# A change to a kernel

A Trainium2 kernel in Tile for eight cores. Each change is traced through the code before it is run; then its result is given, and at the end why.

## The inputs

From the reference program:

~~~python
D_MODEL = 1024
BATCH = 1
SEQ = 512
DEPTH = 1
CTX_LEN = 256
GRID_W = 64
GLA_HEADS = 4
GLA_DK = 128
GLA_DV = 256
GLA_RANK = 16
GLA_TAU = 16.0
GLA_CHUNK = 64
GLA_QK = GLA_HEADS * GLA_DK
GLA_V = GLA_HEADS * GLA_DV
RET_HEADS = 4
RET_DK = 128
RET_DV = 256
RET_CHUNK = 128
RET_QK = RET_HEADS * RET_DK
RET_V = RET_HEADS * RET_DV
ROPE_BASE = 10000.0
N_GROUPS = 4
EXPERTS_PER_GROUP = 8
N_EXPERTS = N_GROUPS * EXPERTS_PER_GROUP
TOP_K = 2
EXPERT_FF = 256
MOE_BLOCK = 128
NORM_EPS = 1e-6
IN_SPLITS = (GLA_QK, GLA_QK, GLA_V, GLA_V, GLA_RANK, GLA_RANK,
             RET_QK, RET_QK, RET_V, RET_V, D_MODEL, D_MODEL)
IN_WIDTH = sum(IN_SPLITS)
kernel_name = 'hybrid_gla_retention_hmoe_dit_block'
_drawn_inputs = setup_float32
def setup_float32(seed: int = 0) -> dict:
    key = jax.random.key(0)
    ks = jax.random.split(key, 24)
    def nrm(k, shape, scale):
        return jax.random.normal(k, shape, jnp.float32) * scale
    D = D_MODEL
    return {
        'x': nrm(ks[0], (BATCH, SEQ, D), 1.0),
        'c': nrm(ks[1], (BATCH, D), 1.0),
        'ctx': nrm(ks[2], (BATCH, CTX_LEN, D), 1.0),
        'c_ctx': nrm(ks[3], (D,), 1.0),
        'w_ada': nrm(ks[4], (DEPTH, D, 6 * D), D ** -0.5),
        'b_ada': nrm(ks[5], (DEPTH, 6 * D), 0.02),
        'norm_mix': 1.0 + nrm(ks[6], (DEPTH, D), 0.05),
        'norm_ffn': 1.0 + nrm(ks[7], (DEPTH, D), 0.05),
        'w_in': nrm(ks[8], (DEPTH, D, IN_WIDTH), D ** -0.5),
        'gla_lr_w': nrm(ks[9], (DEPTH, 2, GLA_RANK, GLA_QK), GLA_RANK ** -0.5),
        'gla_lr_b': nrm(ks[10], (DEPTH, 2, GLA_QK), 0.1),
        'gla_norm': 1.0 + nrm(ks[11], (DEPTH, GLA_DV), 0.05),
        'w_branch_gla': nrm(ks[12], (DEPTH, GLA_V, D), GLA_V ** -0.5),
        'w_branch_ret': nrm(ks[13], (DEPTH, RET_V, D), RET_V ** -0.5),
        'w_out': nrm(ks[14], (DEPTH, D, D), D ** -0.5),
        'w_router_group': nrm(ks[15], (DEPTH, D, N_GROUPS), D ** -0.5),
        'b_router_group': nrm(ks[16], (DEPTH, N_GROUPS), 0.01),
        'w_router_expert': nrm(ks[17], (DEPTH, D, N_EXPERTS), D ** -0.5),
        'b_router_expert': nrm(ks[18], (DEPTH, N_EXPERTS), 0.01),
        'w_expert_gate': nrm(ks[19], (DEPTH, N_EXPERTS, D, EXPERT_FF), D ** -0.5),
        'w_expert_up': nrm(ks[20], (DEPTH, N_EXPERTS, D, EXPERT_FF), D ** -0.5),
        'w_expert_down': nrm(ks[21], (DEPTH, N_EXPERTS, EXPERT_FF, D), EXPERT_FF ** -0.5),
        'norm_final': 1.0 + nrm(ks[22], (D,), 0.05),
    }
def setup_float32(seed=0):
    import zlib
    import numpy as np
    out = dict(_drawn_inputs(seed))
    spreads = {}
    factors = {'b_router_group': 5.789, 'b_router_expert': 2.854, 'gla_lr_b': 2.741}
    for name, (base, spread) in spreads.items():
        noise = np.random.default_rng([zlib.crc32(name.encode()), seed]).standard_normal(out[name].shape)
        drawn = base * np.exp(spread * noise) if base else spread * noise
        out[name] = __import__('jax').numpy.asarray(drawn.astype(out[name].dtype))
    for name, factor in factors.items():
        out[name] = (out[name] * factor).astype(out[name].dtype)
    return out
def setup_inputs():
    return {k: jnp.asarray(v).astype(jnp.bfloat16) for k, v in setup_float32(0).items()}
~~~

## The kernel

This version passes the check below. Parts that the changes do not touch are left out, as marked.

~~~python
import math
from contextlib import ExitStack
import ml_dtypes
import numpy as np
import concourse.bass as bass
from concourse import mybir
BF = mybir.dt.bfloat16
F32 = mybir.dt.float32
U16 = mybir.dt.uint16
F16 = mybir.dt.float16
ACT = mybir.ActivationFunctionType
ALU = mybir.AluOpType
AX = mybir.AxisListType
GROUPS = [list(range(8))]
EPS = 1e-6
def input_shard_spec():
    return {}
def _tables():
    p = np.arange(128)
    f = np.zeros((128, 320), np.float32)
    f[:, 0:128] = np.eye(128)
    same = (p[:, None] // 64 == p[None, :] // 64) & (p[:, None] % 32 == p[None, :] % 32)
    f[:, 128:256] = same / 1024.0
    f[:, 256:320] = (p[:, None] // 64 * 32 + p[:, None] % 32 == p[None, 0:64]) / 1024.0
    b = np.zeros((128, 1412), np.float32)
    b[:, 0:128] = np.eye(128)
    perm = np.zeros((128, 128))
    for m in range(128):
        if m % 64 < 32:
            perm[m + 32, m] = -1.0
        else:
            perm[m - 32, m] = 1.0
    b[:, 128:256] = perm
    b[:, 256:384] = p[:, None] < p[None, :]
    b[:, 384:512] = p[None, :] < p[:, None]
    for m in range(128):
        b[m // 32 % 2, 1156 + m] = 1.0
        b[2 + m // 32 % 2, 1284 + m] = 1.0
    b[0:32, 512:640] = p[0:32, None] == p[None, :] % 32
    for v in range(4):
        for m in range(128):
            o = 4 * v + 2 * (m // 32 % 2)
            b[o:o + 2, 640 + v * 128 + m] = 1.0
    for c in range(4):
        b[4 + 2 * c:6 + 2 * c, 1152 + c] = 1.0
    rope = np.zeros((2, 128, 2, 512), np.float32)
    rope[0, :, 0, :] = 1.0
    t = np.arange(512)
    inv = 10000.0 ** (-np.arange(32, dtype=np.float32) / 32)
    for m in range(128):
        pos = (t // 64) if m < 64 else (t % 64)
        ang = pos.astype(np.float32) * inv[m % 32]
        rope[1, m, 0, :] = np.cos(ang)
        rope[1, m, 1, :] = np.sin(ang)
    core = np.zeros((8, 128, 4), np.float32)
    for r in range(8):
        h = r % 4
        if r < 4:
            core[r, :, 0] = 1.0
        else:
            core[r, :, 1] = 1.0
            for d, base in enumerate((-5.0, -5.5)):
                lg = math.log1p(-(2.0 ** (base - h))) * 16.0
                core[r, :, 2 + d] = lg - math.log(-math.expm1(lg))
    io = np.zeros((128, 516), np.float16)
    io[:, 0:512] = np.arange(1, 513)
    io[:, 512:516] = 1 + 128 * np.arange(4)
    return f, b.astype(ml_dtypes.bfloat16), rope.astype(ml_dtypes.bfloat16), core, io
def kernel(tc, ins, outs):
    nc = tc.nc
    with ExitStack() as es:
        _body(tc, nc, ins, outs, es)
def _body(tc, nc, ins, outs, es):
    V, A, P, T, S = nc.vector, nc.scalar, nc.gpsimd, nc.tensor, nc.sync
    keep = es.enter_context(tc.sbuf_pool(name="keep", bufs=1))
    work = es.enter_context(tc.sbuf_pool(name="wk", bufs=2))
    psum = es.enter_context(tc.psum_pool(name="ps", bufs=1))
    cnt = [0]
    SHARE = {
        "x": "m8a", "wa2": "m8a", "weu1": "m8a",
        "hT": "m8b", "H2": "m8b", "R": "m8b", "wvg": "m8c", "wed0": "m8c",
        "oT0": "m8d", "xg": "m8d", "F": "m8d", "oT1": "m8e", "GG": "m8e",
        "wo0": "m8f", "Y": "m8f", "wo1": "m8g", "part": "m8g",
        "xc": "m4a", "sgate": "m4a", "wa1": "m4b", "wm": "m4b", "th": "m4c", "St": "m4c",
        "w_k": "m2a", "hl": "m2a", "w_q": "m2b", "h2": "m2b", "rope": "m2c", "hf": "m2c", "vl": "m2d", "h2T": "m2d", "dg4": "m2d",
        "AT": "m1a", "h2b": "m1a", "lrl": "m1f", "a2h": "m2a", "of": "m1b", "pkc": "m1b", "dg2": "m1b", "shb": "m2c", "lr512": "m1g", "osrc1": "m1g", "lr256": "m1h", "osrc2": "m1h", "oS1": "m1d", "nr4": "m1d", "dum": "m1c", "ysrc": "m1c",
    }
    WTAG = {"da": ("f512", 5), "dm": ("f512", 5), "xx": ("f512", 5), "r0": ("f512", 5), "ru": ("f512", 5), "a2": ("f512", 5),
            "nj": ("sqj", 2), "sqj": ("sqj", 2), "yg": ("f256", 3), "sil": ("f256", 3), "nb": ("f256", 3)}
    def sb(shape, dt=BF, name=None):
        cnt[0] += 1
        n = name or f"t{cnt[0]}"
        return keep.tile(shape, dt, name=n, tag=SHARE.get(n, n))
    kp = sb
    def wk(shape, dt=BF, tag="w"):
        cnt[0] += 1
        tg, bufs = WTAG.get(tag, (tag, 2))
        return work.tile(shape, dt, name=f"{tag}{cnt[0]}", tag=tg, bufs=bufs)
    def ps(shape, dt=F32, tag="ch"):
        cnt[0] += 1
        return psum.tile(shape, dt, name=f"ps{cnt[0]}", tag=tag, bufs={"ch": 4, "kq": 2, "pj": 2}[tag])
    SYNC = mybir.DependencyInfo(mybir.DependencyClass.Sync, mybir.DependencyReason.DATA)
    ORDER = mybir.DependencyInfo(mybir.DependencyClass.NoSync, mybir.DependencyReason.DATA)
    def after(inst, *deps, kind=SYNC):
        for d in deps:
            tc.add_manual_dep(inst.ins, d.ins.name, kind)
        return inst
    chain = []
    def load(out, in_, *deps, lag=4):
        d = S.dma_start(out=out, in_=in_)
        if len(chain) >= lag:
            after(d, chain[-lag])
        after(d, *deps)
        chain.append(d)
        if pend:
            after(S.dma_start(out=pend[0][0], in_=pend[0][1]), d, kind=ORDER)
            pend.pop(0)
        return d
    pend = []
    A.preload_act_table_set("natural_log_exp_and_others")
# ... lines 121 to 129 left out
    A.dma_start(out=ct[:, 0], in_=ins["c"][0].rearrange("(p k) -> p k", k=8))
    A.dma_start(out=ct[:, 1], in_=ins["c_ctx"][:].rearrange("(p k) -> p k", k=8))
    cb = kp([128, 1412], name="cb")
    A.dma_start(out=cb[:, 0:128], in_=d_b[:, 0:128])
    ident = cb[:, 0:128]
    dum = kp([128, 512], name="dum")
    P.memset(dum[:], 0.0)
    def warm(n, *deps):
        p = ps([128, 512], tag="pj")
        for _ in range(n):
            after(T.matmul(p[:], lhsT=dum[:, 0:128], rhs=dum[:], start=True, stop=True), *deps, kind=ORDER)
# ... lines 141 to 152 left out
    x = sb([128, 4, 1024], name="x")
    def xload(i, n=1):
        return S.dma_start(out=x[:, i:i + n], in_=ins["x"][0, i * 128:(i + n) * 128].rearrange("(t p) d -> p t d", p=128))
    xload(0)
# ... lines 157 to 164 left out
    P.memset(eps[:], EPS)
    def rsqrt_a(out, in_, n, scale=1.0):
        t = wk([128, n], F32, tag=f"rs{n}")
        A.activation(out=t[:], in_=in_, func=ACT.Ln, bias=eps[:], scale=scale)
        return A.activation(out=out, in_=t[:], func=ACT.Exp, scale=-0.5)
    def rsqrt(out, in_, n, scale=None):
        t = wk([128, n], F32, tag=f"rs{n}")
        if scale is None:
            V.tensor_scalar(out=t[:], in0=in_, scalar1=EPS, scalar2=None, op0=ALU.add)
        else:
            V.tensor_scalar(out=t[:], in0=in_, scalar1=scale, scalar2=EPS, op0=ALU.mult, op1=ALU.add)
        P.tensor_tensor(out=out, in0=t[:], in1=mhalf[:, 0:n], op=ALU.pow)
    def exchange(dst, src, pat, kind, sizes=None):
        with tc.collective(replica_groups=GROUPS, shared_outs=[dst], sems=1) as cc:
            (recv,) = cc.sems
            n = cc.remote_dma_broadcast_einops(dst, src, remote_sem=recv, **{kind: pat}, **({"sizes": sizes} if sizes else {}))
            cc.wait_inc(recv, n, acquire=[dst])
    ctf = ct[:].rearrange("p a b -> p (a b)")
    ec = sb([128, 16], F32, name="ec")
    A.activation(out=ec[:], in_=ctf, func=ACT.Exp, scale=-1.0)
    V.tensor_scalar(out=ec[:], in0=ec[:], scalar1=1.0, scalar2=None, op0=ALU.add)
    V.reciprocal(ec[:], ec[:])
    scf = sb([128, 2, 8], F32, name="scf")
    V.tensor_tensor(out=scf[:].rearrange("p a b -> p (a b)"), in0=ec[:], in1=ctf, op=ALU.mult)
    sct = sb([128, 4, 8], name="sct")
    V.tensor_copy(sct[:, 0:2], scf[:])
    V.tensor_tensor(out=sct[:, 2:4], in0=scf[:], in1=sct[:, 0:2], op=ALU.subtract)
# ... lines 192 to 200 left out
    V.tensor_tensor(out=a1[:], in0=pa[:, :, 0:2], in1=bt[:].unsqueeze(2).to_broadcast([128, 2, 2]), op=ALU.add)
# ... lines 202 to 211 left out
    ami = V.scalar_tensor_tensor(out=am[:], in0=g16[:, 8:16, :], scalar=1.0, in1=vt[:, 0:8].unsqueeze(2).to_broadcast([128, 8, 2]), op0=ALU.add, op1=ALU.mult)
    def small(out, in_, *deps):
        return after(S.dma_start(out=out, in_=in_), *(deps or (ami,)))
    chain.append(after(xload(2, 2), a1i))
    def wcols(off, n, dst):
        load(dst, w_in[:, bass.ds(off, n)].rearrange("(k p) c -> p k c", p=128), ami)
    wlr = sb([128, 8, 32], name="wlr")
# ... lines 219 to 234 left out
    def build_h(tiles, cc, hT, eng):
# ... lines 236 to 250 left out
        W = nt * 128
# ... lines 252 to 254 left out
                    ptp = ps([128, 2, W], tag=("kq", "pj", "ch", "ch")[k // 2])
                pt = ptp[:, k % 2]
            else:
                pt = ps([128, W], tag=("kq", "pj", "ch", "ch")[k % 4])[:]
# ... lines 259 to 270 left out
    for j in range(2):
        load(wa2[:, 4 * j:4 * j + 4], w_ada[:, bass.ds(2048 + pid * 512, 512)].rearrange("(p k) c -> p k c", k=8)[:, 4 * j:4 * j + 4])
    def late_small(out, in_):
        pend.append((out, in_))
    ba2 = sb([2, 512], name="ba2")
# ... lines 276 to 290 left out
    nr4 = kp([4, 512], name="nr4")
# ... lines 292 to 295 left out
    io = kp([128, 516], F16, name="io")
# ... lines 297 to 304 left out
    for j in range(4):
        load(wo[j // 2][:, 2 * (j % 2):2 * (j % 2) + 2, :], ins["w_out"][0, j * 256:j * 256 + 256].rearrange("(k p) c -> p k c", p=128))
    def expert_load(nm, dst, e):
        load(dst, ins[nm][0, bass.ds(pid + 8 * e, 1)].rearrange("o (k p) c -> p (o k) c", p=128))
    weg = sb([128, 4, 8, 256], name="weg")
    weu = [sb([128, 2, 8, 256], name="weu0"), None]
    wed = [None, sb([128, 2, 2, 1024], name="wed1")]
# ... lines 312 to 320 left out
    V.tensor_scalar(out=gwm[:], in0=pgw[:], scalar1=isg, scalar2=None, op0=ALU.mult)
    bz = sb([128, 2], F32, name="bz")
    V.scalar_tensor_tensor(out=bz[:], in0=vt[:, 8:10], scalar=isg, in1=core[:, 2:4], op0=ALU.mult, op1=ALU.add)
    gn = sb([128, 2], F32, name="gn")
    V.tensor_scalar(out=gn[:], in0=vt[:, 10:12], scalar1=isg, scalar2=isr, op0=ALU.mult, op1=ALU.add)
    def projT(w, h, W, m=128, dep=None, tag="pj"):
        p = ps([m, W], tag=tag)
        for k in range(8):
            mm = T.matmul(p[:], lhsT=w[:, k, :], rhs=h[:, k, :], start=k == 0, stop=k == 7)
            if dep is not None:
                after(mm, dep, kind=ORDER)
        return p
    Eall = [sb([128, 6, 2], F32), sb([128, 6, 2], F32)]
    last_exp = []
    def low_rank(h, W):
        plr = ps([128, W], tag="pj")
        for k in range(2):
            for g in range(4):
                T.matmul(plr[32 * g:32 * g + 32, :], lhsT=wlr[:, 2 * g + k, :], rhs=h[:, 2 * g + k, :], start=k == 0, stop=k == 1)
        lr = sb([128, W], name=f"lr{W}")
        A.copy(lr[:], plr[:])
        return lr
    def decays(lr, W, need_q, at, d):
        n = W // 128
        out = []
# ... lines 346 to 375 left out
    lrl = low_rank(hT, 512)
    lrc = low_rank(hTc, 256)
    dl, dc = [], []
    for d in range(2):
        dl.append(decays(lrl, 512, True, (2, 0), d))
        dc.append(decays(lrc, 256, False, (0, 4), d))
    def ktrans(kk, n, eng):
        p = ps([128, n, 128], BF)
        for i in range(n):
            T.transpose(p[:, i], kk[:, i * 128:i * 128 + 128], ident)
        t = sb([128, n, 128])
        if eng == 0:
            A.copy(t[:], p[:])
        else:
            V.tensor_copy(t[:], p[:])
        return t
    def rope_apply(w, scale):
        p = projT(w, hT, 512, tag="kq")
        t = wk([128, 512], BF, tag="rt")
        A.activation(out=t[:], in_=p[:], func=ACT.Copy)
        r0 = wk([128, 512], F32, tag="r0")
        V.scalar_tensor_tensor(out=r0[:], in0=p[:], scalar=scale, in1=rope[:, 0], op0=ALU.mult, op1=ALU.mult)
        pp = ps([128, 512])
        T.matmul(pp[:], lhsT=cb[:, 128:256], rhs=t[:], start=True, stop=True)
        u = wk([128, 512], F32, tag="ru")
        V.scalar_tensor_tensor(out=u[:], in0=pp[:], scalar=scale, in1=rope[:, 1], op0=ALU.mult, op1=ALU.mult)
        r = sb([128, 512], F32)
        P.tensor_tensor(out=r[:], in0=r0[:], in1=u[:], op=ALU.add)
        return r
    kr = rope_apply(wk_, 1.0)
    qr = rope_apply(wq, 128.0 ** -0.5)
    pa2 = ps([2, 512])
    for k in range(8):
        T.matmul(pa2[:], lhsT=sct[:, 0:3:2, k], rhs=wa2[:, k, :], start=k == 0, stop=False)
    T.matmul(pa2[:], lhsT=cb[0:2, 0:2], rhs=ba2[:], start=False, stop=True)
    a2h = wk([2, 1024], tag="sqj")
    A.copy(a2h[:, 0:512], pa2[:])
    V.tensor_tensor(out=a2h[:, 512:1024], in0=pa2[:], in1=a2h[:, 0:512], op=ALU.subtract)
    a2g = sb([16, 1024], name="a2g")
    exchange(a2g[:], a2h[:], "R p f -> S (R p) f", "repeat")
    weu[1] = sb([128, 2, 8, 256], name="weu1")
    for e in range(2):
        expert_load("w_expert_up", weu[1][:, e], e + 2)
    pk_ = projT(wk_, hTc, 256)
    pk = sb([128, 256], F32, name="pkc")
    A.copy(pk[:], pk_[:])
    kc = []
    for d in range(2):
        t = sb([128, 256])
        V.tensor_tensor(out=t[:], in0=pk[:], in1=dc[d]["ek"][:], op=ALU.mult)
        kc.append(t)
    vc = sb([128, 2, 256], name="vc")
    pvc = ps([128, 2, 256], tag="pj")
    for t in range(2):
        for k in range(8):
            T.matmul(pvc[:, t], lhsT=hTc[:, k, t * 128:t * 128 + 128], rhs=wvg[:, k, 0:256], start=k == 0, stop=k == 7)
    A.copy(vc[:], pvc[:])
    kcT = [ktrans(kc[d], 2, 0) for d in range(2)]
    kk, qq = [], []
    for d in range(2):
        t = sb([128, 512])
        V.tensor_tensor(out=t[:], in0=kr[:], in1=dl[d]["ek"][:], op=ALU.mult)
        kk.append(t)
    for d in range(2):
        t = sb([128, 512])
        P.tensor_tensor(out=t[:], in0=qr[:], in1=dl[d]["eq"][:], op=ALU.mult)
        qq.append(t)
    klT = [ktrans(kk[d], 4, 0) for d in range(2)]
    vl = sb([128, 4, 256], name="vl")
    sgate = sb([128, 4, 256], F32, name="sgate")
    for t in range(2):
        p = ps([128, 2, 256], tag="pj")
        for b in range(2):
            for k in range(8):
                T.matmul(p[:, b], lhsT=hT[:, k, (2 * t + b) * 128:(2 * t + b) * 128 + 128], rhs=wvg[:, k, 0:256], start=k == 0, stop=k == 7)
        A.copy(vl[:, 2 * t:2 * t + 2], p[:])
    Dst = []
    for d in range(2):
        dd = sb([128, 5], F32)
        ef = Eall[d][:].rearrange("p n c -> p (n c)")
        V.tensor_tensor(out=dd[:], in0=ef[:, 1:10:2], in1=ef[:, 2:12:2], op=ALU.mult)
        Dst.append(dd)
    Sin = [{}, {}]
    prev = [None, None]
    for n in range(5):
        for d in range(2):
            pos_ = n if d == 0 else 5 - n
            if d == 0:
                kT, vv, i = (kcT[0], vc, pos_) if pos_ < 2 else (klT[0], vl, pos_ - 2)
                dcol = n
            else:
                kT, vv, i = (kcT[1], vc, pos_ - 4) if pos_ >= 4 else (klT[1], vl, pos_)
                dcol = pos_ - 1
            p = ps([128, 256])
            T.matmul(p[:], lhsT=kT[:, i], rhs=vv[:, i], start=True, stop=prev[d] is None)
            if prev[d] is not None:
                T.matmul(p[:], lhsT=ident, rhs=prev[d][:], start=False, stop=True)
            s = sb([128, 256])
            if d == 0:
                A.activation(out=s[:], in_=p[:], func=ACT.Copy, scale=Dst[d][:, dcol:dcol + 1])
            else:
                V.tensor_scalar(out=s[:], in0=p[:], scalar1=Dst[d][:, dcol:dcol + 1], scalar2=None, op0=ALU.mult)
            prev[d] = s
            if n >= 1:
                Sin[d][n - 1 if d == 0 else 4 - n] = s
    pA = []
    for d in range(2):
        p = ps([128, 4, 128])
        for i in range(4):
            sl = slice(i * 128, i * 128 + 128)
            lastA = T.matmul(p[:, i], lhsT=kk[d][:, sl], rhs=qq[d][:, sl], start=True, stop=True)
        pA.append(p)
    AT = sb([128, 4, 128], name="AT")
    A.copy(AT[:], pA[0][:])
    V.copy_predicated(AT[:], cb[:, 384:512].bitcast(U16).unsqueeze(1).to_broadcast([128, 4, 128]), pA[1][:])
    last_gate = []
    pre18 = after(A.preload_act_table(ACT.Silu), *last_exp, kind=ORDER)
    for t in range(2):
        p = ps([128, 2, 256], tag="pj")
        for b in range(2):
            for k in range(8):
                T.matmul(p[:, b], lhsT=hT[:, k, (2 * t + b) * 128:(2 * t + b) * 128 + 128], rhs=wvg[:, k, 256:512], start=k == 0, stop=k == 7)
        last_gate.append(after(A.activation(out=sgate[:, 2 * t:2 * t + 2], in_=p[:], func=ACT.Silu), pre18, kind=ORDER))
    wed[0] = sb([128, 2, 2, 1024], name="wed0")
    for e in range(2):
        expert_load("w_expert_down", wed[0][:, e], e)
    oTt = [sb([128, 2, 8, 256], name=f"oT{i}") for i in range(2)]
    oT = [oTt[i // 2][:, i % 2] for i in range(4)]
    ysrc = kp([128, 512], name="ysrc")
    osrc = [None] * 4
    order = (1, 2, 0, 3)
# ... lines 507 to 514 left out
        T.matmul(p, lhsT=AT[:, i], rhs=vl[:, i], start=True, stop=False)
        T.matmul(p, lhsT=qq[0][:, sl], rhs=Sin[0][i][:], start=False, stop=False)
        last_po = T.matmul(p, lhsT=qq[1][:, sl], rhs=Sin[1][i][:], start=False, stop=True)
        bs = wk([128, 6], F32, tag="st")
        V.bn_stats(out=bs[:], in_=p)
        V.bn_aggr(out=mv[:, i], in_=bs[:])
    e2 = sb([128, 4], F32, name="e2")
    V.scalar_tensor_tensor(out=e2[:], in0=mv[:, :, 0], scalar=isg, in1=mv[:, :, 0], op0=ALU.mult, op1=ALU.mult)
    V.scalar_tensor_tensor(out=e2[:], in0=e2[:], scalar=EPS, in1=mv[:, :, 1], op0=ALU.add, op1=ALU.add)
    mu = sb([128, 4], F32, name="mu")
    V.tensor_scalar(out=mu[:], in0=mv[:, :, 0], scalar1=isr, scalar2=-1.0, op0=ALU.mult, op1=ALU.mult)
    rso = sb([128, 4], F32, name="rso")
    P.tensor_tensor(out=rso[:], in0=e2[:], in1=mhalf[:], op=ALU.pow)
    nmu = sb([128, 4], F32, name="nmu")
    V.tensor_tensor(out=nmu[:], in0=mu[:], in1=rso[:], op=ALU.mult)
# ... lines 530 to 535 left out
        on = wk([128, 256], BF, tag="on")
        V.tensor_tensor(out=on[:], in0=nb[:], in1=sgate[:, i], op=ALU.mult)
# ... lines 538 to 541 left out
        last_o.append(A.activation(out=o[:, 0], in_=pt[:, 0], func=ACT.Copy, scale=gn[:, 0:1]))
        V.tensor_scalar(out=o[:, 1], in0=pt[:, 1], scalar1=gn[:, 1:2], scalar2=None, op0=ALU.mult)
# ... lines 544 to 547 left out
        last_gate.append(after(A.activation(out=th[:, b], in_=p[:], func=ACT.Tanh, scale=0.5), pre18, kind=ORDER))
    pre6 = after(A.preload_act_table_set("natural_log_exp_and_others"), *last_gate, *last_o, kind=ORDER)
    with tc.collective(replica_groups=GROUPS, shared_outs=[oT[i] for i in range(4)], sems=4) as cc:
        sems = list(cc.sems)
        ns = []
        for n, i in enumerate(order):
            ns.append(cc.remote_dma_broadcast_einops(oT[i], osrc[i][:].rearrange("p b t -> p (b t)"), remote_sem=sems[n], repeat="R p f -> S p R f"))
        for n, i in enumerate(order):
            cc.wait_inc(sems[n], ns[n], acquire=[oT[i]])
    for i in order:
        p = ps([128, 2, 128])
        ov = oT[i].rearrange("p r (b t) -> p (r b) t", t=128)
        for br_i in range(2):
            for k in range(8):
                T.matmul(p[:, br_i], lhsT=wb[:, br_i * 8 + k, :], rhs=ov[:, br_i * 8 + k, :], start=k == 0, stop=k == 7)
        yg = wk([128, 2, 128], F32, tag="yg")
        V.scalar_tensor_tensor(out=yg[:], in0=th[:, :, i * 128:i * 128 + 128], scalar=1.0, in1=p[:], op0=ALU.add, op1=ALU.mult)
        V.tensor_tensor(out=ysrc[:, i * 128:i * 128 + 128], in0=yg[:, 0], in1=yg[:, 1], op=ALU.add)
    yT = kp([128, 8, 64], name="yT")
    exchange(yT[:], ysrc[:].rearrange("p (s t) -> p s t", t=64), "R p S f -> S p R f", "rearrange")
    nf2 = kp([128, 2, 512], name="nf2")
    for v in range(2):
        p = ps([128, 512])
        T.matmul(p[:], lhsT=cb[0:4, 1156 + v * 128:1284 + v * 128], rhs=nr4[:], start=True, stop=True)
        A.copy(nf2[:, v], p[:])
    bc = kp([128, 4, 512], F32, name="bc")
    for v in range(4):
        p = ps([128, 512])
        sel = cb[0:16, 640 + v * 128:768 + v * 128]
        T.matmul(p[:], lhsT=sel, rhs=a2g[:, 0:512], start=True, stop=False)
        T.matmul(p[:], lhsT=sel, rhs=a2g[:, 512:1024], start=False, stop=True)
        if v == 2:
            V.scalar_tensor_tensor(out=bc[:, v], in0=p[:], scalar=1.0, in1=nf2[:, 0], op0=ALU.add, op1=ALU.mult)
        else:
            A.activation(out=bc[:, v], in_=p[:], func=ACT.Copy, scale=0.5 if v == 0 else 1.0)
    wrf = kp([128, 8, 36], F32, name="wrf")
    V.tensor_copy(wrf[:], wr[:])
    brf = kp([1, 36], F32, name="brf")
    V.tensor_copy(brf[:], br[:])
    onef = kp([1, 64], F32, name="onef")
    P.memset(onef[:], 1.0)
    ones = kp([128, 128], name="ones")
    P.memset(ones[:], 1.0)
    pn = ps([128, 8], BF)
    T.transpose(pn[:], nfr[:], ident[0:8, 0:8])
    nfc = sb([128, 8], F32, name="nfc")
    V.tensor_copy(nfc[:], pn[:])
    pc = ps([128, 4, 4])
    for i in range(4):
        for v in range(2):
            T.matmul(pc[:, i], lhsT=a2g[:, v * 512 + i * 128:v * 512 + i * 128 + 128], rhs=cb[0:16, 1152:1156], start=v == 0, stop=v == 1)
    cc4 = sb([128, 2, 2, 4], F32, name="cc4")
    V.tensor_copy(cc4[:], pc[:].rearrange("p i (v h) -> p v h i", v=2))
    A2c = sb([128, 8], F32, name="A2c")
    V.scalar_tensor_tensor(out=A2c[:], in0=cc4[:, 1].rearrange("p h i -> p (h i)"), scalar=1.0, in1=nfc[:], op0=ALU.add, op1=ALU.mult)
    wrm = kp([128, 8, 36], F32, name="wrm")
    V.tensor_tensor(out=wrm[:], in0=wrf[:], in1=A2c[:].unsqueeze(2).to_broadcast([128, 8, 36]), op=ALU.mult)
    shb = sb([128, 8, 64], F32, name="shb")
    V.tensor_copy(shb[:], cc4[:, 0].rearrange("p h i -> p (h i)").unsqueeze(2).to_broadcast([128, 8, 64]))
    pcs = ps([64, 36])
    for k in range(8):
        T.matmul(pcs[:], lhsT=shb[:, k], rhs=wrf[:, k], start=k == 0, stop=False)
    T.matmul(pcs[:], lhsT=onef[:], rhs=brf[:], start=False, stop=True)
    cst = kp([64, 36], F32, name="cst")
    V.tensor_copy(cst[:], pcs[:])
    ph = ps([128, 512])
# ... lines 614 to 619 left out
    V.tensor_tensor(out=hl[:], in0=ph[:], in1=bc[:, 0], op=ALU.mult)
    V.tensor_tensor(out=hl[:], in0=hl[:], in1=xo[:], op=ALU.add)
    jk = wk([128, 512], BF, tag="nj")
    s1 = wk([128, 1], F32, tag="ns")
    A.activation(out=jk[:], in_=hl[:], func=ACT.Square, accum_out=s1[:])
    pf = ps([128, 2])
    T.matmul(pf[:, 0:1], lhsT=fold, rhs=s1[:], start=True, stop=True)
# ... lines 627 to 631 left out
    A.activation(out=rt_[:], in_=pf[0:64, 1:2], func=ACT.Ln, bias=eps[0:64])
    A.activation(out=r2t[:], in_=rt_[:], func=ACT.Exp, scale=-0.5)
    h2 = sb([128, 512], F32, name="h2")
    V.scalar_tensor_tensor(out=h2[:], in0=hl[:], scalar=r2[:], in1=bc[:, 2], op0=ALU.mult, op1=ALU.mult)
    h2b = sb([128, 512], name="h2b")
    V.tensor_tensor(out=h2b[:], in0=h2[:], in1=bc[:, 1], op=ALU.add)
    H2 = sb([128, 8, 512], name="H2")
# ... lines 639 to 650 left out
    lg = sb([64, 36], F32, name="lg")
    V.scalar_tensor_tensor(out=lg[:], in0=pl[:], scalar=r2t[:], in1=cst[:], op0=ALU.mult, op1=ALU.add)
    nm = sb([64, 8], F32, name="nm")
    V.tensor_reduce(out=nm[:, 0:1], in_=lg[:, 0:4], axis=AX.X, op=ALU.max)
    oh = sb([64, 4], F32, name="oh")
    V.tensor_scalar(out=oh[:], in0=lg[:, 0:4], scalar1=nm[:, 0:1], scalar2=None, op0=ALU.is_ge)
    gd = sb([64, 4], F32, name="gd")
    V.tensor_scalar(out=gd[:], in0=lg[:, 0:4], scalar1=nm[:, 0:1], scalar2=None, op0=ALU.subtract)
    eg = sb([64, 4], F32, name="eg")
    x1 = A.activation(out=eg[:], in_=gd[:], func=ACT.Exp, accum_out=nm[:, 2:3])
    se = sb([64, 4, 8], F32, name="se")
    V.tensor_tensor(out=se[:], in0=lg[:, 4:36].rearrange("p (g e) -> p g e", g=4), in1=oh[:].unsqueeze(2).to_broadcast([64, 4, 8]), op=ALU.mult)
    sel = sb([64, 8], F32, name="sel")
    V.tensor_reduce(out=sel[:], in_=se[:].rearrange("p g e -> p e g"), axis=AX.X, op=ALU.add)
    top = sb([64, 8], F32, name="top")
    V.max(out=top[:], in_=sel[:])
    ed = sb([64, 8], F32, name="ed")
    V.tensor_scalar(out=ed[:], in0=sel[:], scalar1=top[:, 0:1], scalar2=None, op0=ALU.subtract)
    ex = sb([64, 8], F32, name="ex")
    x2 = A.activation(out=ex[:], in_=ed[:], func=ACT.Exp)
    m2 = sb([64, 8], F32, name="m2")
    V.scalar_tensor_tensor(out=m2[:], in0=sel[:], scalar=top[:, 1:2], in1=ex[:], op0=ALU.is_ge, op1=ALU.mult, accum_out=nm[:, 4:5])
    V.tensor_tensor(out=nm[:, 5:6], in0=nm[:, 4:5], in1=nm[:, 2:3], op=ALU.mult)
    V.reciprocal(nm[:, 6:7], nm[:, 5:6])
    V.tensor_scalar(out=m2[:], in0=m2[:], scalar1=nm[:, 6:7], scalar2=None, op0=ALU.mult)
    wt = sb([64, 8, 4], name="wt")
    V.tensor_tensor(out=wt[:], in0=m2[:].unsqueeze(2).to_broadcast([64, 8, 4]), in1=oh[:].unsqueeze(1).to_broadcast([64, 8, 4]), op=ALU.mult)
    after(A.preload_act_table(ACT.Silu), x1, x2, kind=ORDER)
    WT = sb([128, 4, 4], name="WT")
    exchange(WT[:], wt[:], "R (j p) S e -> S (R p) j e", "rearrange", {"p": 16})
    M = sb([128, 4, 4], name="M")
    V.tensor_scalar(out=M[:], in0=WT[:], scalar1=0.0, scalar2=None, op0=ALU.is_gt)
    C = sb([128, 4, 4], name="C")
    P.memset(C[:, 0], 0.0)
    for j in range(3):
        V.tensor_tensor(out=C[:, j + 1], in0=C[:, j], in1=M[:, j], op=ALU.add)
    pp = ps([128, 16])
    T.matmul(pp[:], lhsT=cb[:, 256:384], rhs=M[:].rearrange("p j e -> p (j e)"), start=True, stop=False)
    T.matmul(pp[:], lhsT=ones[:], rhs=C[:].rearrange("p j e -> p (j e)"), start=False, stop=True)
    M1 = sb([128, 4, 4], F32, name="M1")
    V.tensor_tensor(out=M1[:], in0=pp[:].rearrange("p (j e) -> p j e", e=4), in1=io[:, 512:516].unsqueeze(1).to_broadcast([128, 4, 4]), op=ALU.add)
    V.tensor_tensor(out=M1[:], in0=M1[:], in1=M[:], op=ALU.mult)
    slot = sb([128, 4], F32, name="slot")
    V.tensor_reduce(out=slot[:], in_=M1[:], axis=AX.X, op=ALU.add)
    wtok = sb([128, 4], F32, name="wtok")
    GG = sb([128, 2, 4, 512], name="GG")
    G, Gw = GG[:, 0], GG[:, 1]
    for j in range(4):
        V.tensor_scalar(out=G[:, j], in0=io[:, 0:512], scalar1=slot[:, j:j + 1], scalar2=None, op0=ALU.is_equal)
    V.tensor_reduce(out=wtok[:], in_=WT[:], axis=AX.X, op=ALU.add)
    for j in range(4):
        V.tensor_scalar(out=Gw[:, j], in0=io[:, 0:512], scalar1=slot[:, j:j + 1], scalar2=wtok[:, j:j + 1], op0=ALU.is_equal, op1=ALU.mult)
    xg = sb([128, 8, 512], name="xg")
    pgu = [ps([128, 4, 128]) for _ in range(4)]
    def gu(k):
        for e in range(4):
            for w_i, w in enumerate((weg[:, e], weu[e // 2][:, e % 2])):
                for b in range(2):
                    T.matmul(pgu[e][:, w_i * 2 + b], lhsT=w[:, k, b * 128:b * 128 + 128], rhs=xg[:, k, e * 128:e * 128 + 128], start=k + w_i + b == 0, stop=k == 7 and w_i + b == 2)
    for i in range(8):
        p = ps([128, 512], tag=("pj", "kq")[i % 2])
        for j in range(4):
            T.matmul(p[:], lhsT=H2[:, j // 2 * 4 + i // 4 * 2 + j % 2, (i % 4) * 128:(i % 4) * 128 + 128], rhs=G[:, j], start=j == 0, stop=j == 3)
        if i % 2 == 0:
            V.tensor_copy(xg[:, i], p[:])
        else:
            A.copy(xg[:, i], p[:])
        if i > 0:
            gu(i - 1)
    gu(7)
    St = sb([128, 4, 512], name="St")
    hid = []
    for e in range(4):
        s = wk([128, 2, 128], F32, tag="sil")
        A.activation(out=s[:], in_=pgu[e][:, 0:2], func=ACT.Silu)
        t = sb([128, 2, 128])
        V.tensor_tensor(out=t[:], in0=s[:], in1=pgu[e][:, 2:4], op=ALU.mult)
        hid.append(t)
    for e in range(4):
        p = ps([128, 4, 128], BF)
        for j in range(4):
            T.transpose(p[:, j], Gw[:, j, e * 128:e * 128 + 128], ident)
        V.tensor_copy(St[:, e], p[:].rearrange("p a b -> p (a b)"))
    Y = sb([128, 4, 1024], name="Y")
    for e in range(4):
        for h in range(2):
            py = ps([128, 512], tag=("pj", "kq")[h])
            for b in range(2):
                T.matmul(py[:], lhsT=hid[e][:, b], rhs=wed[e // 2][:, e % 2, b, h * 512:h * 512 + 512], start=b == 0, stop=b == 1)
            if h == 0:
                A.copy(Y[:, e, 0:512], py[:])
            else:
                V.tensor_copy(Y[:, e, 512:1024], py[:])
    part = sb([128, 8, 512], name="part")
    R = sb([128, 8, 512], name="R")
    F = sb([128, 8, 512], name="F")
    hf = sb([128, 512], F32, name="hf")
    of = sb([128, 512], name="of")
    out_v = outs[0][0].rearrange("(r a l) (h f) -> a h l r f", a=2, l=32, h=2)
    for a in range(2):
        for j in range(2):
            for h in range(2):
                p = ps([128, 512], tag=("ch", "kq")[h])
                for e in range(4):
                    T.matmul(p[:], lhsT=St[:, e, (2 * a + j) * 128:(2 * a + j) * 128 + 128], rhs=Y[:, e, h * 512:h * 512 + 512], start=e == 0, stop=e == 3)
                if h == 0:
                    V.tensor_copy(part[:, 4 * a + 2 * h + j], p[:])
                else:
                    A.copy(part[:, 4 * a + 2 * h + j], p[:])
        exchange(R[64 * a:64 * a + 64], part[:, 4 * a:4 * a + 4], "R (S p) q f -> S (q p) R f", "rearrange", {"p": 16})
    for a in range(2):
        rows = slice(64 * a, 64 * a + 64)
        pr = ps([128, 512], tag="pj")
        for r in range(8):
            T.matmul(pr[rows, :], lhsT=ident[rows, rows], rhs=R[rows, r], start=r == 0, stop=r == 7)
        V.tensor_tensor(out=hf[rows, :], in0=pr[rows, :], in1=bc[rows, 3], op=ALU.mult)
        V.tensor_tensor(out=hf[rows, :], in0=hf[rows, :], in1=hl[rows, :], op=ALU.add)
        jk = wk([128, 512], BF, tag="nj")
        s1 = wk([128, 1], F32, tag="ns")
        A.activation(out=jk[rows, :], in_=hf[rows, :], func=ACT.Square, accum_out=s1[rows, :])
        pf = ps([128, 1], tag="pj")
        T.matmul(pf[rows, :], lhsT=fold[rows, rows], rhs=s1[rows, :], start=True, stop=True)
        t = wk([128, 1], F32, tag="fe")
        V.tensor_scalar(out=t[rows, :], in0=pf[rows, :], scalar1=EPS, scalar2=None, op0=ALU.add)
        r3 = wk([128, 1], F32, tag="r3")
        P.tensor_tensor(out=r3[rows, :], in0=t[rows, :], in1=mhalf[rows, 0:1], op=ALU.pow)
        V.scalar_tensor_tensor(out=of[rows, :], in0=hf[rows, :], scalar=r3[rows, :], in1=nf2[rows, 1], op0=ALU.mult, op1=ALU.mult)
        exchange(F[rows], of[rows, :], "R p f -> S p R f", "repeat")
        for h in range(2):
            S.dma_start(out=out_v[a, h], in_=F[64 * a + 32 * h:64 * a + 32 * h + 32])
~~~

## The check

Each version is built for the chip and then run in the instruction-level simulator with its race detector on. The run must end, and the outputs must be finite and agree with the reference within bounds. A version can fail by a data race, a semaphore race, a deadlock, NaN or inf, wrong values, a read of memory that it has not written, or a refusal by the build. The simulator fills memory that was never written with NaN and refuses most reads of bytes that still belong to an earlier tile. Tile gives a tile its slot at its first write; tiles of one tag take their slots in the order in which the code first writes them, while other ready work may be reordered; a deadlock over slots is found when the kernel is built.

## Change 1, to the kernel above

~~~diff
--- before.py
+++ after.py
@@ -7,12 +7,15 @@
 BF = mybir.dt.bfloat16
 F32 = mybir.dt.float32
 U16 = mybir.dt.uint16
+I32 = mybir.dt.int32
 F16 = mybir.dt.float16
 ACT = mybir.ActivationFunctionType
 ALU = mybir.AluOpType
 AX = mybir.AxisListType
 GROUPS = [list(range(8))]
 EPS = 1e-6
+WN = 128
+PK = 256
 def input_shard_spec():
     return {}
 def _tables():
@@ -64,7 +67,7 @@
                 core[r, :, 2 + d] = lg - math.log(-math.expm1(lg))
     io = np.zeros((128, 516), np.float16)
     io[:, 0:512] = np.arange(1, 513)
-    io[:, 512:516] = 1 + 128 * np.arange(4)
+    io[:, 512:516] = 1 + WN * np.arange(4)
     return f, b.astype(ml_dtypes.bfloat16), rope.astype(ml_dtypes.bfloat16), core, io
 def kernel(tc, ins, outs):
     nc = tc.nc
@@ -79,11 +82,11 @@
     SHARE = {
         "x": "m8a", "wa2": "m8a", "weu1": "m8a",
         "hT": "m8b", "H2": "m8b", "R": "m8b", "wvg": "m8c", "wed0": "m8c",
-        "oT0": "m8d", "xg": "m8d", "F": "m8d", "oT1": "m8e", "GG": "m8e",
+        "oT0": "m8d", "xg": "m8d", "F": "m8d", "oT1": "m8e", "Gw": "m8e", "H2T": "m8d",
         "wo0": "m8f", "Y": "m8f", "wo1": "m8g", "part": "m8g",
         "xc": "m4a", "sgate": "m4a", "wa1": "m4b", "wm": "m4b", "th": "m4c", "St": "m4c",
         "w_k": "m2a", "hl": "m2a", "w_q": "m2b", "h2": "m2b", "rope": "m2c", "hf": "m2c", "vl": "m2d", "h2T": "m2d", "dg4": "m2d",
-        "AT": "m1a", "h2b": "m1a", "lrl": "m1f", "a2h": "m2a", "of": "m1b", "pkc": "m1b", "dg2": "m1b", "shb": "m2c", "lr512": "m1g", "osrc1": "m1g", "lr256": "m1h", "osrc2": "m1h", "oS1": "m1d", "nr4": "m1d", "dum": "m1c", "ysrc": "m1c",
+        "AT": "m1a", "h2b": "m1a", "lrl": "m1f", "a2h": "m2a", "of": "m1b", "pkc": "m1b", "dg2": "m1b", "shb": "m2c", "G": "m2d", "hid0": "kc0", "hid1": "kc1", "hid2": "first0", "Y3": "m2c", "St3": "m1f", "G3": "m1a", "lr512": "m1g", "osrc1": "m1g", "lr256": "m1h", "osrc2": "m1h", "oS1": "m1d", "nr4": "m1d", "dum": "m1c", "ysrc": "m1c",
     }
     WTAG = {"da": ("f512", 5), "dm": ("f512", 5), "xx": ("f512", 5), "r0": ("f512", 5), "ru": ("f512", 5), "a2": ("f512", 5),
             "nj": ("sqj", 2), "sqj": ("sqj", 2), "yg": ("f256", 3), "sil": ("f256", 3), "nb": ("f256", 3)}
@@ -421,7 +424,7 @@
     A.copy(pk[:], pk_[:])
     kc = []
     for d in range(2):
-        t = sb([128, 256])
+        t = sb([128, 256], name=f"kc{d}")
         V.tensor_tensor(out=t[:], in0=pk[:], in1=dc[d]["ek"][:], op=ALU.mult)
         kc.append(t)
     vc = sb([128, 2, 256], name="vc")
@@ -470,7 +473,7 @@
             T.matmul(p[:], lhsT=kT[:, i], rhs=vv[:, i], start=True, stop=prev[d] is None)
             if prev[d] is not None:
                 T.matmul(p[:], lhsT=ident, rhs=prev[d][:], start=False, stop=True)
-            s = sb([128, 256])
+            s = sb([128, 256], name="first0" if n == 0 and d == 0 else None)
             if d == 0:
                 A.activation(out=s[:], in_=p[:], func=ACT.Copy, scale=Dst[d][:, dcol:dcol + 1])
             else:
@@ -586,6 +589,10 @@
     V.tensor_copy(brf[:], br[:])
     onef = kp([1, 64], F32, name="onef")
     P.memset(onef[:], 1.0)
+    z16 = kp([128, 16], name="z16")
+    P.memset(z16[:], 0.0)
+    C = kp([128, 17], name="C")
+    P.memset(C[:, 0:1], 0.0)
     ones = kp([128, 128], name="ones")
     P.memset(ones[:], 1.0)
     pn = ps([128, 8], BF)
@@ -678,70 +685,152 @@
     after(A.preload_act_table(ACT.Silu), x1, x2, kind=ORDER)
     WT = sb([128, 4, 4], name="WT")
     exchange(WT[:], wt[:], "R (j p) S e -> S (R p) j e", "rearrange", {"p": 16})
-    M = sb([128, 4, 4], name="M")
-    V.tensor_scalar(out=M[:], in0=WT[:], scalar1=0.0, scalar2=None, op0=ALU.is_gt)
-    C = sb([128, 4, 4], name="C")
-    P.memset(C[:, 0], 0.0)
-    for j in range(3):
-        V.tensor_tensor(out=C[:, j + 1], in0=C[:, j], in1=M[:, j], op=ALU.add)
-    pp = ps([128, 16])
-    T.matmul(pp[:], lhsT=cb[:, 256:384], rhs=M[:].rearrange("p j e -> p (j e)"), start=True, stop=False)
-    T.matmul(pp[:], lhsT=ones[:], rhs=C[:].rearrange("p j e -> p (j e)"), start=False, stop=True)
-    M1 = sb([128, 4, 4], F32, name="M1")
-    V.tensor_tensor(out=M1[:], in0=pp[:].rearrange("p (j e) -> p j e", e=4), in1=io[:, 512:516].unsqueeze(1).to_broadcast([128, 4, 4]), op=ALU.add)
-    V.tensor_tensor(out=M1[:], in0=M1[:], in1=M[:], op=ALU.mult)
+    MT = sb([128, 4, 4], name="MT")
+    wej = WT[:].rearrange("p j e -> p e j")
+    V.tensor_scalar(out=MT[:], in0=wej, scalar1=0.0, scalar2=None, op0=ALU.is_gt)
+    V.tensor_tensor_scan(out=C[:, 1:17], data0=MT[:].rearrange("p e j -> p (e j)"), data1=z16[:], initial=0.0, op0=ALU.add, op1=ALU.add)
+    pq = ps([128, 21])
+    T.matmul(pq[:, 0:16], lhsT=cb[:, 256:384], rhs=MT[:].rearrange("p e j -> p (e j)"), start=True, stop=False)
+    T.matmul(pq[:, 0:16], lhsT=ones[:], rhs=C[:, 0:16], start=False, stop=True)
+    T.matmul(pq[:, 16:21], lhsT=ones[:], rhs=C[:, 0:17:4], start=True, stop=True)
+    pos = pq[:, 0:16].rearrange("p (e j) -> p e j", j=4)
+    S1 = sb([128, 4, 4], F32, name="S1")
+    V.scalar_tensor_tensor(out=S1[:], in0=pos, scalar=1.0, in1=MT[:], op0=ALU.add, op1=ALU.mult)
     slot = sb([128, 4], F32, name="slot")
-    V.tensor_reduce(out=slot[:], in_=M1[:], axis=AX.X, op=ALU.add)
+    V.tensor_reduce(out=slot[:], in_=S1[:].rearrange("p e j -> p j e"), axis=AX.X, op=ALU.add)
+    G = sb([128, 4, PK], name="G")
+    for j in range(4):
+        V.tensor_scalar(out=G[:, j], in0=io[:, 0:PK], scalar1=slot[:, j:j + 1], scalar2=None, op0=ALU.is_equal)
+    offi = sb([1, 8], I32, name="offi")
+    V.tensor_scalar(out=offi[:, 0:5], in0=pq[0:1, 16:21], scalar1=float(PK), scalar2=None, op0=ALU.min)
+    reg = [0] + [T.value_load(offi[0:1, e:e + 1], min_val=0, max_val=PK) for e in range(1, 4)]
+    off = sb([128, 5], F32, name="off")
+    V.tensor_copy(off[:], pq[:, 16:21])
+    cnt_ = sb([128, 5], F32, name="cnt")
+    V.tensor_tensor(out=cnt_[:, 0:4], in0=off[:, 1:5], in1=off[:, 0:4], op=ALU.subtract)
+    ov = sb([1, 8], F32, name="ov")
+    V.tensor_scalar(out=ov[:, 0:4], in0=cnt_[0:1, 0:4], scalar1=float(WN), scalar2=None, op0=ALU.is_gt)
+    V.tensor_reduce(out=ov[:, 4:5], in_=ov[:, 0:4], axis=AX.X, op=ALU.max)
+    V.tensor_scalar(out=ov[:, 5:6], in0=off[0:1, 4:5], scalar1=float(PK), scalar2=2.0, op0=ALU.is_gt, op1=ALU.mult)
+    V.tensor_tensor(out=ov[:, 4:5], in0=ov[:, 4:5], in1=ov[:, 5:6], op=ALU.max)
+    ovi = sb([1, 8], I32, name="ovi")
+    V.tensor_copy(ovi[:, 0:5], ov[:, 0:5])
+    dpos = sb([128, 4, 4], F32, name="dpos")
+    V.tensor_tensor(out=dpos[:], in0=pos, in1=off[:, 0:4].unsqueeze(2).to_broadcast([128, 4, 4]), op=ALU.subtract)
+    cov = sb([128, 4, 4], F32, name="cov")
+    V.scalar_tensor_tensor(out=cov[:], in0=dpos[:], scalar=float(WN), in1=MT[:], op0=ALU.is_lt, op1=ALU.mult)
+    V.scalar_tensor_tensor(out=cov[:], in0=pos, scalar=float(PK), in1=cov[:], op0=ALU.is_lt, op1=ALU.mult)
+    S2 = sb([128, 4, 4], F32, name="S2")
+    V.tensor_tensor(out=S2[:], in0=dpos[:], in1=io[:, 512:516].unsqueeze(2).to_broadcast([128, 4, 4]), op=ALU.add)
+    V.tensor_tensor(out=S2[:], in0=S2[:], in1=cov[:], op=ALU.mult)
+    row = sb([128, 4], F32, name="row")
+    V.tensor_reduce(out=row[:], in_=S2[:].rearrange("p e j -> p j e"), axis=AX.X, op=ALU.add)
     wtok = sb([128, 4], F32, name="wtok")
-    GG = sb([128, 2, 4, 512], name="GG")
-    G, Gw = GG[:, 0], GG[:, 1]
+    V.tensor_reduce(out=wtok[:], in_=WT[:], axis=AX.X, op=ALU.add)
+    Gw = sb([128, 4, 4 * WN], name="Gw")
     for j in range(4):
-        V.tensor_scalar(out=G[:, j], in0=io[:, 0:512], scalar1=slot[:, j:j + 1], scalar2=None, op0=ALU.is_equal)
-    V.tensor_reduce(out=wtok[:], in_=WT[:], axis=AX.X, op=ALU.add)
-    for j in range(4):
-        V.tensor_scalar(out=Gw[:, j], in0=io[:, 0:512], scalar1=slot[:, j:j + 1], scalar2=wtok[:, j:j + 1], op0=ALU.is_equal, op1=ALU.mult)
-    xg = sb([128, 8, 512], name="xg")
-    pgu = [ps([128, 4, 128]) for _ in range(4)]
+        V.tensor_scalar(out=Gw[:, j], in0=io[:, 0:4 * WN], scalar1=row[:, j:j + 1], scalar2=wtok[:, j:j + 1], op0=ALU.is_equal, op1=ALU.mult)
+    xg = sb([128, 8, PK + WN], name="xg")
+    P.memset(xg[:, :, PK:], 0.0)
+    part = sb([128, 8, 512], name="part")
+    P.memset(part[:], 0.0)
+    pgu = [ps([128, 4, WN]) for _ in range(4)]
+    def gate_up(p, e, k, win):
+        for w_i, w in enumerate((weg[:, e], weu[e // 2][:, e % 2])):
+            for b in range(2):
+                T.matmul(p[:, w_i * 2 + b], lhsT=w[:, k, b * 128:b * 128 + 128], rhs=win, start=k + w_i + b == 0, stop=k == 7 and w_i + b == 2)
     def gu(k):
         for e in range(4):
-            for w_i, w in enumerate((weg[:, e], weu[e // 2][:, e % 2])):
-                for b in range(2):
-                    T.matmul(pgu[e][:, w_i * 2 + b], lhsT=w[:, k, b * 128:b * 128 + 128], rhs=xg[:, k, e * 128:e * 128 + 128], start=k + w_i + b == 0, stop=k == 7 and w_i + b == 2)
+            gate_up(pgu[e], e, k, xg[:, k, bass.ds(reg[e], WN)])
     for i in range(8):
-        p = ps([128, 512], tag=("pj", "kq")[i % 2])
+        p = ps([128, PK], tag=("pj", "kq")[i % 2])
         for j in range(4):
             T.matmul(p[:], lhsT=H2[:, j // 2 * 4 + i // 4 * 2 + j % 2, (i % 4) * 128:(i % 4) * 128 + 128], rhs=G[:, j], start=j == 0, stop=j == 3)
         if i % 2 == 0:
-            V.tensor_copy(xg[:, i], p[:])
+            V.tensor_copy(xg[:, i, 0:PK], p[:])
         else:
-            A.copy(xg[:, i], p[:])
+            A.copy(xg[:, i, 0:PK], p[:])
         if i > 0:
             gu(i - 1)
     gu(7)
     St = sb([128, 4, 512], name="St")
-    hid = []
-    for e in range(4):
-        s = wk([128, 2, 128], F32, tag="sil")
-        A.activation(out=s[:], in_=pgu[e][:, 0:2], func=ACT.Silu)
-        t = sb([128, 2, 128])
-        V.tensor_tensor(out=t[:], in0=s[:], in1=pgu[e][:, 2:4], op=ALU.mult)
-        hid.append(t)
-    for e in range(4):
+    cnt_h = [3, 2, 1, 0]
+    def hidden(p, width, rare=False):
+        s = wk([128, 2, width], F32, tag="sil")
+        A.activation(out=s[:], in_=p[:, 0:2], func=ACT.Silu)
+        t = wk([128, 2, width], BF, tag="on") if rare else sb([128, 2, width], name=f"hid{cnt_h.pop()}")
+        V.tensor_tensor(out=t[:], in0=s[:], in1=p[:, 2:4], op=ALU.mult)
+        return t
+    def down(out, h, e, mm=WN):
+        for c in range(2):
+            py = ps([128, 512], tag=("pj", "kq")[c])
+            for b in range(2):
+                T.matmul(py[0:mm], lhsT=h[:, b], rhs=wed[e // 2][:, e % 2, b, c * 512:c * 512 + 512], start=b == 0, stop=b == 1)
+            if c == 0:
+                A.copy(out[0:mm, 0:512], py[0:mm])
+            else:
+                V.tensor_copy(out[0:mm, 512:1024], py[0:mm])
+    def weights_by_slot(out, w):
         p = ps([128, 4, 128], BF)
         for j in range(4):
-            T.transpose(p[:, j], Gw[:, j, e * 128:e * 128 + 128], ident)
-        V.tensor_copy(St[:, e], p[:].rearrange("p a b -> p (a b)"))
+            T.transpose(p[0:WN, j], w[:, j], ident)
+        V.tensor_copy(out, p[0:WN].rearrange("p a b -> p (a b)"))
+    hid = [hidden(pgu[e], WN) for e in range(4)]
+    for e in range(4):
+        weights_by_slot(St[0:WN, e], Gw[:, :, e * WN:e * WN + WN])
     Y = sb([128, 4, 1024], name="Y")
     for e in range(4):
-        for h in range(2):
-            py = ps([128, 512], tag=("pj", "kq")[h])
-            for b in range(2):
-                T.matmul(py[:], lhsT=hid[e][:, b], rhs=wed[e // 2][:, e % 2, b, h * 512:h * 512 + 512], start=b == 0, stop=b == 1)
-            if h == 0:
-                A.copy(Y[:, e, 0:512], py[:])
-            else:
-                V.tensor_copy(Y[:, e, 512:1024], py[:])
-    part = sb([128, 8, 512], name="part")
+        down(Y[:, e], hid[e], e)
+    ENG = [mybir.EngineType.PE, mybir.EngineType.Activation, mybir.EngineType.DVE, mybir.EngineType.Pool, mybir.EngineType.SP]
+    over = nc.values_load(ovi[0:1, 4:5], min_val=0, max_val=2)
+    with tc.If(over == 1):
+        S3 = sb([128, 4, 4], F32, name="S3")
+        V.tensor_tensor(out=S3[:], in0=MT[:], in1=cov[:], op=ALU.subtract)
+        V.scalar_tensor_tensor(out=S3[:], in0=dpos[:], scalar=float(1 - WN), in1=S3[:], op0=ALU.add, op1=ALU.mult)
+        G3 = sb([128, 4, WN], name="G3")
+        St3 = sb([128, 512], name="St3")
+        Y3 = sb([128, 1024], name="Y3")
+        for e in range(4):
+            long = nc.values_load(ovi[0:1, e:e + 1], min_val=0, max_val=1)
+            with tc.If(long != 0):
+                start = T.value_load(offi[0:1, e:e + 1], min_val=0, max_val=PK - WN)
+                p3 = ps([128, 4, WN])
+                for k in range(8):
+                    gate_up(p3, e, k, xg[:, k, bass.ds(start + WN, WN)])
+                h3 = hidden(p3, WN, True)
+                for j in range(4):
+                    V.tensor_scalar(out=G3[:, j], in0=io[:, 0:WN], scalar1=S3[:, e, j:j + 1], scalar2=wtok[:, j:j + 1], op0=ALU.is_equal, op1=ALU.mult)
+                weights_by_slot(St3[0:WN], G3)
+                down(Y3, h3, e)
+                for a in range(2):
+                    for j in range(2):
+                        for h in range(2):
+                            p = ps([128, 512], tag=("ch", "kq")[h])
+                            t = 2 * a + j
+                            T.matmul(p[:], lhsT=St3[0:WN, t * 128:t * 128 + 128], rhs=Y3[0:WN, h * 512:h * 512 + 512], start=True, stop=True)
+                            V.tensor_tensor(out=part[:, 4 * a + 2 * h + j], in0=p[:], in1=part[:, 4 * a + 2 * h + j], op=ALU.add)
+    with tc.If(over == 2):
+        wd = sb([128, 4, 4], F32, name="wd")
+        V.tensor_tensor(out=wd[:], in0=MT[:], in1=cov[:], op=ALU.subtract)
+        V.tensor_tensor(out=wd[:], in0=wd[:], in1=wej, op=ALU.mult)
+        H2T = sb([128, 8, 512], name="H2T")
+        for i in range(8):
+            p = ps([128, 4, 128], BF)
+            for j in range(4):
+                T.transpose(p[:, j], H2[:, j // 2 * 4 + i // 4 * 2 + j % 2, (i % 4) * 128:(i % 4) * 128 + 128], ident)
+            V.tensor_copy(H2T[:, i], p[:].rearrange("p a b -> p (a b)"))
+        for e in range(4):
+            for t in range(4):
+                p3 = ps([128, 4, 128])
+                for k in range(8):
+                    gate_up(p3, e, k, H2T[:, k, t * 128:t * 128 + 128])
+                h3 = hidden(p3, 128, True)
+                for h in range(2):
+                    p = ps([128, 512], tag=("pj", "kq")[h])
+                    for b in range(2):
+                        T.matmul(p[:], lhsT=h3[:, b], rhs=wed[e // 2][:, e % 2, b, h * 512:h * 512 + 512], start=b == 0, stop=b == 1)
+                    q = t // 2 * 4 + 2 * h + t % 2
+                    V.scalar_tensor_tensor(out=part[:, q], in0=p[:], scalar=wd[:, e, t:t + 1], in1=part[:, q], op0=ALU.mult, op1=ALU.add)
     R = sb([128, 8, 512], name="R")
     F = sb([128, 8, 512], name="F")
     hf = sb([128, 512], F32, name="hf")
@@ -752,11 +841,9 @@
             for h in range(2):
                 p = ps([128, 512], tag=("ch", "kq")[h])
                 for e in range(4):
-                    T.matmul(p[:], lhsT=St[:, e, (2 * a + j) * 128:(2 * a + j) * 128 + 128], rhs=Y[:, e, h * 512:h * 512 + 512], start=e == 0, stop=e == 3)
-                if h == 0:
-                    V.tensor_copy(part[:, 4 * a + 2 * h + j], p[:])
-                else:
-                    A.copy(part[:, 4 * a + 2 * h + j], p[:])
+                    T.matmul(p[:], lhsT=St[0:WN, e, (2 * a + j) * 128:(2 * a + j) * 128 + 128], rhs=Y[0:WN, e, h * 512:h * 512 + 512], start=e == 0, stop=e == 3)
+                q = 4 * a + 2 * h + j
+                V.tensor_tensor(out=part[:, q], in0=p[:], in1=part[:, q], op=ALU.add)
         exchange(R[64 * a:64 * a + 64], part[:, 4 * a:4 * a + 4], "R (S p) q f -> S (q p) R f", "rearrange", {"p": 16})
     for a in range(2):
         rows = slice(64 * a, 64 * a + 64)
~~~

### Trace

1. Diff in order.
   - Constants `I32`, `WN = 128`, `PK = 256`; the `io` tail keeps 1, 129, 257, 385.
   - SHARE: `Gw` in m8e, `H2T` in m8d, `G` in m2d, `hid0..2` in kc0, kc1, first0, `Y3` in m2c, `St3` in m1f, `G3` in m1a.
   - `kc` tiles and the first state get names.
   - `z16` and a 17-column `C` are made early, with memsets on GpSimd.
   - Routing: a scan, one PSUM tile `pq` [128,21], packed slots, integer offsets, PE registers, overflow flags.
   - `xg` shrinks to [128,8,384]; `part` is zeroed early; gate/up reads register-offset windows.
   - Helper functions; two `tc.If` blocks; the final combine adds into `part` on VectorE.

2. Does the scan give the right prefix? `MT` is ordered (e j), 16 columns. State starts at 0.0 and each step adds `MT` and then zero. `C[:, 1:17]` is the inclusive prefix and `C[:, 0:1]` is the memset zero, so `C[:, 0:16]` is exclusive. Values are at most 16, exact in bf16. `z16` and column 0 are written by memsets before the scan and matmul. All 17 columns have a writer.

3. `pq[:, 0:16]` takes the strict triangle (`p[:, None] < p[None, :]`, as lhsT, earlier partitions) plus the all-partition sum of `C`. That is the position packed by expert, then j, then p. `pq[:, 16:21]` uses `C[:, 0:17:4]`, columns 0, 4, 8, 12, 16: five offsets, the same on every partition. Does its `start=True` damage the first group in the same bank? The Trainium skill's PSUM page says such a start clears bits over the bank, not data, and the first group has finished adding. Closed.

4. Can one token occupy two slots on a core? `expert_load` takes expert pid + 8e, one per group, and `oh` selects a single group apart from an exact tie. So at most one e is set per (p, j), and the sum over e in `slot` picks one position plus 1. `G` compares it with 1..256. Position 0 gives column 0, position 255 gives column 255; 256 and above give no column.

5. Window bounds. `offi` is clipped at 256, and `reg` is 0 or a loaded value in 0..256. `bass.ds(reg[e], 128)` ends at 384 at most, the width of `xg`. Columns 256..383 are memset on GpSimd; columns 0..255 are copied from PSUM for each i, and `gu(i-1)` follows the copy of its k. The last trip `gu(7)` follows the copy of i = 7. Every column a window can reach has been written.

6. Are the window rows matched to `Gw`? `dpos` is pos minus off[e]; `row` is dpos + 1 + 128e where covered. For e = 3, dpos = 5, row is 390, matching `io` column 389, which is column 5 of expert 3's block. Gate/up column 5 of expert 3 is packed column off[3] + 5. A window spilling into another expert's tokens meets a zero row in `St`. If off[e] exceeds 256 the clipped window is zeros and `cov` is zero through `pos < PK`. Consistent.

7. Overflow flag: `ov[:, 0:4]` are per-expert flags, column 4 their maximum, column 5 is 2 where the total exceeds 256. `ovi[:, 0:5]` reads only written columns. For over = 1 the total is at most 256, so a long expert has at least 129 tokens and off at most 127, within `max_val=PK - WN`. The second window starts at 255 at most and ends at 383. `S3` is dpos - 127, so dpos 128 gives 1 and dpos 255 gives 128. Correct, and `over == 2` cannot hold too.

8. Branch over = 2: `wd` is the uncovered weight. `H2T[:, i]` transposes the same `H2` slices the gather uses, so columns are t * 128 + token. `q = t // 2 * 4 + 2 * h + t % 2` equals 4a + 2h + j with t = 2a + j: t = 3, h = 1 gives 7 both ways. Each uncovered pair is added once.

9. Slots in shared tags.
   - m8d: oT0, xg, H2T, F. The last `xg` read is in the first If, before `H2T` is written; F comes last.
   - m8b: `H2` is last read in the second If; R is written after it by the exchange.
   - m2c: shb, then Y3, then hf. m1a: AT, h2b, G3.
   - m8g: wo1, then `part`, whose memset waits for the output projection; nothing that projection needs follows that memset.
   - kc0 and kc1 are read by the transposes long before; first0 feeds only the n = 1 matmul and is not in `Sin`, which starts at n = 1.
   `cnt_h.pop()` yields 0, 1, 2, 3, so the hid tags are met in that order.
   The tail of m2d before `G` lies partly in omitted lines (`h2T` and `dg4`), and the verdict does not lean on them.

10. PSUM deadlock? `pq` and four `pgu` tiles share four "ch" slots. Readers of `pq` are S1, offi, off, dpos, cov on VectorE, all before the gathers and independent of `pgu`. PE's register load waits on `offi`, which needs only `pq`. After the hidden products release each `pgu`, the transposes take the slots. No cycle. Inside the branches one p3, one transpose tile and some of the products rotate over the four "ch" slots; the other products take "pj" and "kq".

11. Operand legality. GpSimd only memsets SBUF here. `scalar_tensor_tensor` with `pos` has one PSUM input each time, so does the final add (`p` in PSUM, `part` in SBUF). All two-input operands start at partition 0, so the quadrant rule holds. The four-part accumulation in `gate_up` sets start on the first matmul of the bank only; the other columns find clear bits and overwrite, as the skill's PSUM rule allows. Each [128,4,128] fp32 tile is exactly 2 KiB.

12. Space: hid loses 3 * 512 B of own tags; `St3` adds 1024 B if m1f has no other tenant; small tiles add roughly 0.6 KiB net. Growth is near zero.

13. Values of `part`: memset 0 on GpSimd, optional additions, then `p + part` rounded once when no branch ran, the same rounding as the copy. All eight q are written before their half's exchange, each half of four after its own h and j loops. Is the bf16 addition in the branches a large error? At most a few roundings per element.

14. Weighing. No ordering or index fault appears. The remaining exposure is in what the builder does with register-valued windows and with branch-local tiles on shared single-slot tags. The riskiest new access is `xg[:, k, bass.ds(reg[e], WN)]`; it is closed by the clip `scalar1=float(PK)` with `op0=ALU.min` and by `P.memset(xg[:, :, PK:], 0.0)`. The forecast is that the version passes.

Verdict before the run: it passes the check (chance of passing: 73 in 100).

### Result

The version passed the check.

## Why change 1 passed

A near version deadlocked:

~~~text
concourse.bass_interp.DeadlockException: Deadlock detected!
Tile R_2736 (needed by I-2764, InstRemoteDMABroadcastHostgenTriggerAnt from kernel.py::181) is waiting for a slot of tag 'm8b' of pool 'keep' (bufs=1); all of that tag's slots are held by H2_1143.
Tile Y3_1550 (needed by I-1544, BassTileConditionalBlock from kernel.py::785) is waiting for a slot of tag 'm2a' of pool 'keep' (bufs=1); all of that tag's slots are held by hl_1122.
If the tiles on a line above must be live at the same time, raise bufs= for their tag or give some of them another tag.
[cut]
~~~

From that version to this one:

~~~diff
--- before.py
+++ after.py
@@ -87,5 +87,5 @@
         "xc": "m4a", "sgate": "m4a", "wa1": "m4b", "wm": "m4b", "th": "m4c", "St": "m4c",
         "w_k": "m2a", "hl": "m2a", "w_q": "m2b", "h2": "m2b", "rope": "m2c", "hf": "m2c", "vl": "m2d", "h2T": "m2d", "dg4": "m2d",
-        "AT": "m1a", "h2b": "m1a", "lrl": "m1f", "a2h": "m2a", "of": "m1b", "pkc": "m1b", "dg2": "m1b", "shb": "m2c", "G": "m2d", "hid0": "kc0", "hid1": "kc1", "hid2": "first0", "Y3": "m2a", "St3": "m1f", "G3": "m1a", "lr512": "m1g", "osrc1": "m1g", "lr256": "m1h", "osrc2": "m1h", "oS1": "m1d", "nr4": "m1d", "dum": "m1c", "ysrc": "m1c",
+        "AT": "m1a", "h2b": "m1a", "lrl": "m1f", "a2h": "m2a", "of": "m1b", "pkc": "m1b", "dg2": "m1b", "shb": "m2c", "G": "m2d", "hid0": "kc0", "hid1": "kc1", "hid2": "first0", "Y3": "m2c", "St3": "m1f", "G3": "m1a", "lr512": "m1g", "osrc1": "m1g", "lr256": "m1h", "osrc2": "m1h", "oS1": "m1d", "nr4": "m1d", "dum": "m1c", "ysrc": "m1c",
     }
     WTAG = {"da": ("f512", 5), "dm": ("f512", 5), "xx": ("f512", 5), "r0": ("f512", 5), "ru": ("f512", 5), "a2": ("f512", 5),
@@ -592,4 +592,6 @@
     z16 = kp([128, 16], name="z16")
     P.memset(z16[:], 0.0)
+    C = kp([128, 17], name="C")
+    P.memset(C[:, 0:1], 0.0)
     ones = kp([128, 128], name="ones")
     P.memset(ones[:], 1.0)
@@ -687,5 +689,4 @@
     wej = WT[:].rearrange("p j e -> p e j")
     V.tensor_scalar(out=MT[:], in0=wej, scalar1=0.0, scalar2=None, op0=ALU.is_gt)
-    C = sb([128, 17], name="C")
     V.tensor_tensor_scan(out=C[:, 1:17], data0=MT[:].rearrange("p e j -> p (e j)"), data1=z16[:], initial=0.0, op0=ALU.add, op1=ALU.add)
     pq = ps([128, 21])
~~~

The easiest place to break is a branch tile on a shared one-slot tag. `Y3` is first written inside `tc.If(over == 1)`, and the block is scheduled as a unit, so its slot must be free before the block. Here `Y3` has tag m2c, after `rope` and `shb`; the last printed reader of `shb` is the `pcs` matmul, long before the block, and `hf` follows later in code order.

The near version put `Y3` in m2a, the tag of `hl`. `hl` is read after the block: `in1=hl[rows, :]` in the final section. That read needs `hf`, so `pr`, so `R`, so `part`, which the block itself adds into. The block therefore waits for `hl` to die, and `hl` cannot die before the block. The message names that pair: `Y3_1550`, needed by a `BassTileConditionalBlock`, against `hl_1122`. Its other line, `R_2736` waiting for `H2_1143`, is likely downstream: the second block still reads `H2`, and it comes after the stuck one.

The rule, that a slot frees only after all accesses of its previous tile, comes from the tag scheme and the message. The near diff also moves `C` earlier and adds its column-0 memset; without that memset `C[:, 0:16]` would read an unwritten column. The deadlock message says nothing of that.

On a chip. No chip run of this version is shown, and a pass in the simulator leaves that open.

The trace in hindsight. The forecast was right, and step 9 decided it: m2c is "shb, then Y3, then hf", which is the safe order. It gave only the order; it did not say that `shb` ends at the `pcs` matmul, nor examine why `hl` in m2a would be fatal.

Step 12 says "hid loses 3 * 512 B of own tags". All four `hid` tiles were unnamed before; three now share tags, and at 2 × 128 bf16 each is 512 B, so 1536 B is right. That number holds.

Step 9 omits `rope` in m2c and `AT` is listed rightly in m1a. Step 14 leaves branch-local tiles as an open doubt; the pass settles it for the checker. Step 9 admits left-out lines for m2d.

To carry over. When a tile first written inside a Tile conditional block takes a one-slot tag, check that the tag's previous tile has its last read before the block, not in code that depends on the block's output.
